# A change to a kernel

A Trainium2 kernel in Tile. Each change is traced through the code before it is run; then its result is given, and at the end why.

## The inputs

From the reference program:

~~~python
D_MODEL = 1024
BATCH = 1
SEQ = 256
DEPTH = 1
N_MEM = 256
EPS = 1e-6
GLA_HEADS = 4
GLA_DK = D_MODEL // 16
GLA_DV = D_MODEL // 8
GLA_RANK = 16
GLA_GATE_NORMALIZER = 16.0
GLA_CHUNK = 64
MOBA_HEADS = 4
MOBA_DH = D_MODEL // 16
MOBA_BLOCK = 256
MOBA_TOPK = 3
MOBA_QBLOCK = 128
MEM_HEADS = 4
MEM_DH = D_MODEL // 16
GLA_QK_W = GLA_HEADS * GLA_DK
GLA_V_W = GLA_HEADS * GLA_DV
MOBA_W = MOBA_HEADS * MOBA_DH
MEM_W = MEM_HEADS * MEM_DH
D_MIX = GLA_V_W + MOBA_W + MEM_W
IN_SPLITS = (GLA_QK_W, GLA_QK_W, GLA_V_W, GLA_V_W, GLA_RANK, MOBA_W, MOBA_W, MOBA_W, MEM_W)
D_IN = sum(IN_SPLITS)
N_GROUPS = 4
EXPERTS_PER_GROUP = 8
N_EXPERTS = N_GROUPS * EXPERTS_PER_GROUP
MOE_TOPK = 2
MOE_FF = D_MODEL // 2
MOE_BLOCK = 128
kernel_name = 'hymba_gla_moba_mem_hmoe_layer'
_drawn_inputs = setup_inputs
def setup_inputs(seed: int = 0) -> dict:
    key = jax.random.key(seed)
    ks = jax.random.split(key, 24)
    L = DEPTH
    def nrm(k, shape, fan_in):
        return jax.random.normal(k, shape, jnp.float32) * fan_in ** -0.5
    def gain(k, shape):
        return 1.0 + 0.02 * jax.random.normal(k, shape, jnp.float32)
    return {
        'x': jax.random.normal(ks[0], (BATCH, SEQ, D_MODEL), jnp.float32),
        'mem': jax.random.normal(ks[1], (BATCH, N_MEM, D_MODEL), jnp.float32),
        'attn_norm_g': gain(ks[2], (L, D_MODEL)),
        'mem_norm_g': gain(ks[3], (L, D_MODEL)),
        'w_in': nrm(ks[4], (L, D_MODEL, D_IN), D_MODEL),
        'w_gla_gk': nrm(ks[5], (L, GLA_RANK, GLA_QK_W), GLA_RANK),
        'b_gla_gk': 0.1 * jax.random.normal(ks[6], (L, GLA_QK_W), jnp.float32),
        'gla_out_norm_g': gain(ks[7], (L, GLA_DV)),
        'moba_q_norm_g': gain(ks[8], (L, MOBA_DH)),
        'moba_k_norm_g': gain(ks[9], (L, MOBA_DH)),
        'w_mem_kv': nrm(ks[10], (L, D_MODEL, 2 * MEM_W), D_MODEL),
        'mem_q_norm_g': gain(ks[11], (L, MEM_DH)),
        'mem_k_norm_g': gain(ks[12], (L, MEM_DH)),
        'w_out': nrm(ks[13], (L, D_MIX, D_MODEL), D_MIX),
        'ffn_norm_g': gain(ks[14], (L, D_MODEL)),
        'w_router_group': nrm(ks[15], (L, D_MODEL, N_GROUPS), D_MODEL),
        'b_router_group': 0.01 * jax.random.normal(ks[16], (L, N_GROUPS), jnp.float32),
        'w_router_expert': nrm(ks[17], (L, N_GROUPS, D_MODEL, EXPERTS_PER_GROUP), D_MODEL),
        'b_router_expert': 0.01 * jax.random.normal(ks[18], (L, N_GROUPS, EXPERTS_PER_GROUP), jnp.float32),
        'w_gate': nrm(ks[19], (L, N_EXPERTS, D_MODEL, MOE_FF), D_MODEL),
        'w_up': nrm(ks[20], (L, N_EXPERTS, D_MODEL, MOE_FF), D_MODEL),
        'w_down': nrm(ks[21], (L, N_EXPERTS, MOE_FF, D_MODEL), MOE_FF),
    }
def setup_inputs(seed=0):
    import zlib
    import numpy as np
    out = dict(_drawn_inputs(seed))
    spreads = {}
    factors = {'mem_norm_g': 8.0,
     'gla_out_norm_g': 25.131,
     'moba_q_norm_g': 29.929,
     'moba_k_norm_g': 29.432,
     'mem_q_norm_g': 8.0,
     'mem_k_norm_g': 8.0,
     'b_router_group': 62.178,
     'b_router_expert': 25.006,
     'b_gla_gk': 2.903,
     'ffn_norm_g': 8.0}
    for name, (base, spread) in spreads.items():
        noise = np.random.default_rng([zlib.crc32(name.encode()), seed]).standard_normal(out[name].shape)
        drawn = base * np.exp(spread * noise) if base else spread * noise
        out[name] = jnp.asarray(drawn.astype(out[name].dtype))
    for name, factor in factors.items():
        out[name] = (out[name] * factor).astype(out[name].dtype)
    return out
~~~

## The kernel

This version passes the check below. Parts that the changes do not touch are left out, as marked.

~~~python
from contextlib import ExitStack
import numpy as np
import concourse.bass as bass
import concourse.tile as tile
from concourse import mybir
from concourse.masks import make_identity
F32 = mybir.dt.float32
F32R = mybir.dt.float32r
BF16 = mybir.dt.bfloat16
I32 = mybir.dt.int32
U32 = mybir.dt.uint32
AF = mybir.ActivationFunctionType
# ... lines 13 to 15 left out
P = 128
T = 256
NT = T // P
D = 1024
KD = D // P
FF = 512
KF = FF // P
NE = 32
# ... lines 24 to 26 left out
NBLK = 16
EPS = 1e-6
BIG = 1e30
RING = 17
W4 = 4
LATE = 3
H4 = 4
SLOPES = [2.0 ** (-8.0 * (h + 1) / H4) for h in range(H4)]
def layer(tc, x, mem, attn_norm_g, mem_norm_g, w_in, w_gla_gk, b_gla_gk, gla_out_norm_g,
# ... lines 36 to 39 left out
    with ExitStack() as ctx:
        const = ctx.enter_context(tc.tile_pool(name="const", bufs=1))
        keep = ctx.enter_context(tc.tile_pool(name="keep", bufs=1))
        oh_pool = ctx.enter_context(tc.tile_pool(name="oh", bufs=2))
        ring = ctx.enter_context(tc.tile_pool(name="ring", bufs=RING))
        psum = ctx.enter_context(tc.tile_pool(name="psum", bufs=1, space=PSUM))
        fctx = ctx.enter_context(ExitStack())
        stage = fctx.enter_context(tc.tile_pool(name="stage", bufs=2))
        work = fctx.enter_context(tc.tile_pool(name="work", bufs=4))
        small = fctx.enter_context(tc.tile_pool(name="small", bufs=2))
        load = nc.sync.dma_start
        def bank(tag, name):
            return psum.tile([P, 512], F32, tag=tag, name=name, bufs=4 if tag == "mm" else 2)
        def slot(name, dtype=F32):
            return ring.tile([P, 2048], dtype, tag="chunk", name=name)
        def chunk(src, name, shape, v=None):
            v = slot(name) if v is None else v
            if len(shape) == 2:
                v = v.rearrange("p (a b) -> p a b", a=shape[0])
            else:
                v = v.rearrange("p (a b c) -> p a b c", a=shape[0], b=shape[1])
            load(out=v, in_=src)
            return v
        def load_rows(src, t, name):
# ... lines 64 to 73 stand in the diff
        nc.gpsimd.memset(mhalf, -0.5)
        hT = [slot(f"hT{n}", F32R).rearrange("p (a b) -> p a b", a=KD) for n in range(2)]
# ... lines 76 to 122 stand in the diff
        posm = keep.tile([P, NT, NE], F32, name="posm")
        gates = keep.tile([P, NT, NE], F32, name="gates")
        blk_pos = keep.tile([P, NT, NBLK], F32, name="blk_pos")
        blk_gate = keep.tile([P, NT, NBLK], F32, name="blk_gate")
        blk_e = keep.tile([P, NBLK], F32, name="blk_e")
        blk_n = keep.tile([P, 1], I32, name="blk_n")
        cur = keep.tile([P, 1], F32, name="cur")
        tot = keep.tile([P, NE], F32, name="tot")
        dec = keep.tile([P, 8], F32, name="dec")
        def batch_onehot(b):
            oh = oh_pool.tile([P, NT, EB, C], F32, name=f"oh{b}", tag="oh")
            nc.vector.tensor_tensor(oh, iota_s.unsqueeze(1).unsqueeze(1).to_broadcast([P, NT, EB, C]),
                                    posm[:, :, EB * b:EB * b + EB].unsqueeze(3).to_broadcast([P, NT, EB, C]),
                                    op=ALU.is_equal)
            return oh
        def rstd_of(ss, n, width, name):
            ms = small.tile([P, n], F32, name="ms_" + name, tag="ms")
            nc.vector.tensor_scalar(ms, ss, 1.0 / width, EPS, op0=ALU.mult, op1=ALU.add)
            r = small.tile([P, n], F32, name="rs_" + name, tag="rs")
            nc.gpsimd.tensor_tensor(r, ms, mhalf[:, 0:n], op=ALU.pow)
            return r
        def split(src, hi, lo):
            nc.scalar.copy(hi, src)
            nc.vector.tensor_tensor(lo, src, hi.bitcast(F32), op=ALU.subtract)
        PASSES = ((0, 0), (0, 1), (1, 0))
        def split_w(src, name):
            n = src.shape[1]
# ... lines 150 to 192 stand in the diff
                                compare_op=ALU.is_ge, fill=0)
        nc.gpsimd.memset(amask[0:64, 64:128], 0)
        ltri = const.tile([P, P], BF16, name="ltri")
        nc.gpsimd.memset(ltri, 1.0)
        nc.gpsimd.affine_select(out=ltri, in_=ltri, pattern=[[1, P]], base=-1, channel_multiplier=-1,
# ... lines 198 to 260 stand in the diff
            qn = work.tile([P, 512], F32, name="qn_" + name, tag="w2")[:, 0:64 * n]
            nc.scalar.activation(qn, ps, AF.Square)
            ss = small.tile([P, n], F32, name="ss_" + name, tag="ss")
            nc.vector.tensor_reduce(ss, qn.rearrange("p (a b) -> p a b", b=64), axis=AX.X, op=ALU.add)
            r = rstd_of(ss, n, 64, name)
            nc.vector.tensor_tensor(qn.rearrange("p (a b) -> p a b", b=64), ps.rearrange("p (a b) -> p a b", b=64),
                                    r.unsqueeze(2).to_broadcast([P, n, 64]), op=ALU.mult)
            return qn
        def heads_T(qns, n, g0, dst, name):
            for t, qn in enumerate(qns):
                pt = bank("tr", f"ptn_{name}{t}").rearrange("p (a b) -> p a b", a=4)
                for j in range(n // 2):
                    nc.tensor.transpose(pt[:, j], qn[:, P * j:P * j + P], ident)
                a = n // 4
                nc.vector.tensor_tensor(dst[:, :, P * t:P * t + P].rearrange("p (a b) c -> p a b c", a=a),
                                        pt[:, 0:n // 2].rearrange("p (a b) c -> p a b c", a=a),
                                        graw[:, g0:g0 + a].unsqueeze(2).unsqueeze(3).to_broadcast([P, a, 2, P]),
                                        op=ALU.mult)
# ... lines 279 to 342 stand in the diff
            else:
                for par in range(2):
                    nc.vector.tensor_reduce(nm[:, par:4:2], sc[par], axis=AX.X, op=ALU.max, negate=True)
                srcs = [sc[h % 2][:, h // 2] for h in range(H4)]
            nc.vector.tensor_scalar(nm, nm, 0.125, None, op0=ALU.mult)
            for h in range(H4):
                nc.scalar.activation(pe[:, h, 0:n], srcs[h], AF.Exp, bias=nm[:, h:h + 1], scale=0.125,
                                     accum_out=den[:, h:h + 1])
            rd = small.tile([P, 4], F32, name="rd_" + name, tag="rd")
            nc.vector.reciprocal(rd, den)
            for h in range(H4):
                nc.vector.tensor_scalar(pe[:, h, 0:n], pe[:, h, 0:n], rd[:, h:h + 1], None, op0=ALU.mult)
            for jb in range(n // P):
                pt = bank("tr", f"ptp_{name}{jb}").rearrange("p (a b) -> p a b", a=4)
                for h in range(H4):
                    nc.tensor.transpose(pt[:, h], pe[:, h, P * jb:P * jb + P], ident)
                nc.scalar.copy(pT[:, jb, :, P * t:P * t + P], pt)
        def scores(qT, kT, t, n, name):
            ps = [bank("at", f"ps_{name}{par}").rearrange("p (a b) -> p a b", a=2)[:, :, 0:n] for par in range(2)]
            for pr in range(2):
                for par in range(2):
                    s = slice(64 * par, 64 * par + 64)
                    nc.tensor.matmul(ps[par][:, pr], qT[s, pr, P * t:P * t + P], kT[s, pr, 0:n], start=True, stop=True)
            return ps
        def pv(vals, pT, causal, k0, name):
            for pr in range(2):
                po = bank("at", f"po_{name}{pr}")[:, 0:T]
                for jb in range(NT):
                    j0 = P * jb if causal else 0
                    for par in range(2):
                        h = 2 * pr + par
                        d = slice(64 * par, 64 * par + 64)
                        nc.tensor.matmul(po[d, j0:T], vals[:, jb, 64 * h:64 * h + 64], pT[:, jb, h, j0:T],
                                         start=(jb == 0), stop=(jb == 1), skip_group_check=True)
                split(po, mix[1][:, 0, k0 + pr], mix[1][:, 1, k0 + pr])
        mbP = keep.tile([P, NT, H4, T], F32, name="mbP", tag="xn")
# ... lines 379 to 390 stand in the diff
            po = bank("mm", f"po_g{t}")
            for h in range(H4):
                nc.tensor.matmul(po[:, P * h:P * h + P], aT[h % 2][:, 2 * t + h // 2], vg[:, t, P * h:P * h + P],
                                 start=(h == 0), stop=False, skip_group_check=True)
            for pr in range(2):
                for cc in range(2):
                    c = 2 * t + cc
                    if c > 0:
                        nc.tensor.matmul(po[64 * cc:64 * cc + 64, 256 * pr:256 * pr + 256],
                                         qd[:, pr, 64 * c:64 * c + 64], st[c][:, pr], start=False, stop=True,
                                         skip_group_check=True)
            po_g.append(po)
        on = [sg1[:, 512 + 512 * t:1024 + 512 * t] for t in range(NT)]
        for t in range(NT):
            sq = work.tile([P, 512], F32, name=f"sq_g{t}", tag="w2")
            nc.scalar.activation(sq, po_g[t], AF.Square)
            ss = small.tile([P, 4], F32, name=f"ss_g{t}", tag="ss")
            nc.vector.tensor_reduce(ss, sq.rearrange("p (a b) -> p a b", b=P), axis=AX.X, op=ALU.add)
            r = rstd_of(ss, 4, P, f"g{t}")
# ... lines 410 to 416 stand in the diff
            softmax_T(scores(mqT, mkT, t, T, f"mm{t}"), T, None, mmP, t, f"mm{t}")
        for t, ps in enumerate(proj(w_r, hT, "p_r")):
            rs = work.tile([P, 512], F32, name=f"rs{t}", tag="w2")
            nc.scalar.activation(rs, ps, AF.Silu)
            nc.vector.tensor_tensor(on[t], on[t], rs, op=ALU.mult)
            pt = bank("tr", f"pt_g{t}").rearrange("p (a b) -> p a b", a=4)
            for h in range(H4):
                nc.tensor.transpose(pt[:, h], on[t][:, P * h:P * h + P], ident)
            tg = work.tile([P, 4, P], F32, name=f"tg_g{t}", tag="w2")
            nc.scalar.activation(tg, pt, AF.Copy, scale=gno)
# ... lines 427 to 433 stand in the diff
            wp = split_w(w_o[(k // 2 + 2) % 4][:, k % 2:k % 2 + 1], name)
            for t in ts:
                for half in range(2):
                    for n, (a, b) in enumerate(PASSES):
                        nc.tensor.matmul(po[t][half], mix[k // 4][:, a, k % 4, P * t:P * t + P],
                                         wp[b][:, 0, 512 * half:512 * half + 512],
# ... lines 440 to 456 stand in the diff
            xT = stage.tile([P, KD, P], F32, name=f"xT{t}", tag="hi")
# ... lines 458 to 470 stand in the diff
            return v.to_broadcast([P, NT, n])
        iota_e2, iota_g2 = (v.unsqueeze(1).to_broadcast([P, NT, NE]) for v in (iota_e, iota_g))
        gm = sm_tile([P, NT, 8], "gm")
        gi = sm_tile([P, NT, 8], "gi", U32)
        for t in range(NT):
            nc.vector.max(gm[:, t], lg[:, t, 0:8])
            nc.vector.max_index(gi[:, t], gm[:, t], lg[:, t, 0:8])
# ... lines 478 to 482 left out
        nc.vector.scalar_tensor_tensor(le, pen, -BIG, lg[:, :, 8:40], op0=ALU.mult, op1=ALU.add)
# ... lines 484 to 495 left out
        nc.vector.tensor_tensor(sel, s0, s1, op=ALU.add)
        pp = bank("at", "pp")
        nc.tensor.matmul(pp[:, 0:32], ltri, sel[:, 0], start=True, stop=True)
        nc.tensor.matmul(pp[:, 32:64], ones, sel[:, 0], start=True, stop=False)
        nc.tensor.matmul(pp[:, 32:64], ltri, sel[:, 1], start=False, stop=True)
        nc.vector.scalar_tensor_tensor(posm, pp[:, 0:64].rearrange("p (a b) -> p a b", a=NT), 1.0, sel,
# ... lines 502 to 508 stand in the diff
        den = sm_tile([P, NT], "dng")
        ex4 = sm_tile([P, NT, 4], "ex4")
        exl = sm_tile([P, NT, NE], "exl")
        for t in range(NT):
            nc.scalar.activation(ex4[:, t], lg[:, t, 0:4], AF.Exp, bias=ng[:, t, 0:1], accum_out=den[:, t:t + 1])
            nc.scalar.activation(exl[:, t], le[:, t], AF.Exp, bias=ng[:, t, 1:2])
        nc.vector.tensor_tensor(exl, exl, sel, op=ALU.mult)
        den2 = sm_tile([P, NT], "den2")
        nc.vector.tensor_reduce(den2, exl, axis=AX.X, op=ALU.add)
        nc.vector.tensor_tensor(den2, den2, den, op=ALU.mult)
        nc.vector.reciprocal(den, den2)
        nc.vector.tensor_tensor(gates, exl, wide(den.unsqueeze(2), NE), op=ALU.mult)
        pt = bank("at", "ptot")
        nc.tensor.matmul(pt[:, 0:32], ones, sel[:, 0], start=True, stop=False)
# ... lines 523 to 530 stand in the diff
        def gather(oh, name):
            xg = ex.tile([P, KD, P], F32, name="xg_" + name, tag="xg", bufs=1)
            pgs = [bank("tr", f"pg_{name}{q}").rearrange("p (a b) -> p a b", a=4) for q in range(2)]
            for t in range(NT):
                for q in range(2):
                    for j in range(4):
                        nc.tensor.matmul(pgs[q][:, j], xn[:, t, 4 * q + j], oh[:, t], start=(t == 0 and j == 0),
                                         stop=(t == NT - 1), skip_group_check=True)
            for q in range(2):
                nc.vector.tensor_tensor(xg[:, 4 * q:4 * q + 4], pgs[q],
                                        g_ffn[:, 4 * q:4 * q + 4].unsqueeze(2).to_broadcast([P, 4, P]), op=ALU.mult)
            return xg
        def swiglu_T(pg, pu, name):
            sg = ex.tile([P, FF], F32, name="sg_" + name, tag="sg", bufs=1)
            nc.scalar.activation(sg, pg, AF.Silu)
            nc.vector.tensor_tensor(sg, sg, pu, op=ALU.mult)
            ph = bank("tr", "ph_" + name).rearrange("p (a b) -> p a b", a=4)
# ... lines 548 to 552 left out
        def spread(ohg, name):
            ps = bank("tr", "pst_" + name)[:, 0:T]
# ... lines 555 to 559 left out
        def combine(sT, pdn, name, cols):
# ... lines 561 to 563 left out
            for t in range(NT):
                pc = bank("at", f"pc_{name}{t}{cols}")[:, 0:n]
# ... lines 566 to 576 left out
        tiles = {}
# ... lines 578 to 600 left out
        def batch(b, final=False):
# ... lines 602 to 631 left out
            else:
                prefetch(len(loads))
                for c in range(8):
# ... lines 635 to 643 left out
                    if c in (3, 5, 6, 7):
                        c0 = {3: 0, 5: 4}.get(c, c) * P
# ... lines 646 to 648 left out
        def overflow_blocks():
# ... lines 650 to 662 left out
            shp = [P, NBLK, NE]
# ... lines 664 to 688 left out
        def overflow():
            nblk = nc.values_load(blk_n[0:1, 0:1], min_val=0, max_val=NBLK)
            with tc.For_i(0, nblk, 1):
# ... lines 692 to 715 left out
                for i in range(KD):
                    for w, ps in ((w_gate, pg), (w_up, pu)):
                        wt = ex.tile([P, 1, FF], F32, name="ovw", tag="y", bufs=2)
                        src = w[0, bass.ds(e, 1)].rearrange("e (p i) f -> p e i f", i=KD)
# ... lines 720 to 723 left out
                for i in range(KF):
                    for half in range(2):
                        wt = ex.tile([P, 1, FF], F32, name="ovw", tag="y", bufs=2)
                        src = w_down[0, bass.ds(e, 1)].rearrange("e (i p) n -> p e i n", p=P)
# ... lines 728 to 742 left out
def kernel(**inputs):
# ... lines 744 to 747 left out
    for name in _INS:
        a = np.ascontiguousarray(inputs[name])
        arrays[f"in_{name}_dram"] = a
        args.append(nc.dram_tensor(f"in_{name}_dram", a.shape, mybir.dt.from_np(a.dtype), kind="ExternalInput").ap())
    args.append(nc.dram_tensor("out_0_dram", (1, T, D), F32, kind="ExternalOutput").ap())
# ... lines 753 to 756 left out
~~~

## The check

Each version is built for the chip and then run in the instruction-level simulator with its race detector on. The run must end, and the outputs must be finite and agree with the reference within bounds. A version can fail by a data race, a semaphore race, a deadlock, NaN or inf, wrong values, a read of memory that it has not written, or a refusal by the build. The simulator fills memory that was never written with NaN and refuses most reads of bytes that still belong to an earlier tile. Tile gives a tile its slot at its first write; tiles of one tag take their slots in the order in which the code first writes them, while other ready work may be reordered; a deadlock over slots is found when the kernel is built.

## Change 1, to the kernel above

~~~diff
--- before.py
+++ after.py
@@ -64,10 +64,6 @@
             r = work.tile([P, D], F32, name=name, tag="w4", bufs=W4)
             load(out=r, in_=src[0, P * t:P * t + P])
             return r
-        def load_p8(src, name):
-            t = const.tile([P, KD], F32, name=name)
-            load(out=t, in_=src[0].rearrange("(p i) -> p i", i=KD))
-            return t
         ident = const.tile([P, P], F32, name="ident")
         make_identity(nc, ident)
         mhalf = const.tile([P, 8], F32, name="mhalf")
@@ -76,47 +72,57 @@
         memT = [slot(f"memT{n}", F32R).rearrange("p (a b) -> p a b", a=KD) for n in range(2)]
         sg0, sg1, sh0, sh1 = slot("sg0"), slot("sg1"), slot("sh0"), slot("sh1")
         mix = [slot(f"mix{n}", F32R).rearrange("p (a b c) -> p a b c", a=2, b=4) for n in range(2)]
-        nc.vector.memset(sg0, 0.0)
-        nc.vector.memset(sg1, 0.0)
-        for s in (sh0, sh1):
+        for s in (sg0, sg1, sh0, sh1):
             nc.gpsimd.memset(s[:, 0:1], 0.0)
         for s in [m[:, 0, 0, 0:2] for m in mix] + [m[:, 0, 0:2] for m in hT + memT]:
             nc.gpsimd.memset(s.bitcast(F32), 0.0)
-        win = w_in[0].rearrange("(p i) e -> p i e", i=KD)
+        win = w_in[0].rearrange("(i p) e -> p i e", p=P)
+        def win_half(src, c0, name, h):
+            return chunk(src[:, 4 * h:4 * h + 4, c0:c0 + 512], f"{name}{h}", (4, 512))
         def win_chunk(src, c0, name):
-            return [chunk(src[:, 4 * h:4 * h + 4, c0:c0 + 512], f"{name}{h}", (4, 512)) for h in range(2)]
+            return [win_half(src, c0, name, h) for h in range(2)]
+        def load_gain(g, name):
+            t = work.tile([P, D], F32, name=name, tag="gain", bufs=1)
+            load(out=t, in_=g[0:1, :].broadcast_to([P, D]))
+            return t
         x2 = keep.tile([P, NT, D], F32, name="x2")
-        for t in range(NT):
-            load(out=x2[:, t], in_=x[0, P * t:P * t + P])
-        g_attn = load_p8(attn_norm_g, "g_attn")
+        load(out=x2[:, 0], in_=x[0, 0:P])
+        g_attn = load_gain(attn_norm_g, "g_attn")
+        load(out=x2[:, 1], in_=x[0, P:T])
+        w_mb = win_chunk(win, 1552, "w_mb")
         wlr = const.tile([P, KD, 16], F32, name="wlr")
         load(out=wlr, in_=win[:, :, 1536:1552])
-        w_qk = win_chunk(win, 0, "w_qk")
-        wgk = work.tile([16, 256], F32, name="wgk", tag="w2")
+        w_qk = [win_half(win, 0, "w_qk", 0)]
+        mems = [load_rows(mem, 0, "mem0")]
+        w_qk.append(win_half(win, 0, "w_qk", 1))
+        wgk = sg0[0:16, 512:768]
         load(out=wgk, in_=w_gla_gk[0])
         bgk = const.tile([P, 2], F32, name="bgk")
         load(out=bgk, in_=b_gla_gk[0].rearrange("(n p) -> p n", p=P))
+        mems.append(load_rows(mem, 1, "mem1"))
+        g_mem = load_gain(mem_norm_g, "g_mem")
         graw = const.tile([P, 4], F32, name="graw")
         for c, g in enumerate((moba_q_norm_g, moba_k_norm_g, mem_q_norm_g, mem_k_norm_g)):
             for half in range(2):
-                load(out=graw[64 * half:64 * half + 64, c:c + 1], in_=g[0].rearrange("(p o) -> p o", o=1))
-        w_mb = win_chunk(win, 1552, "w_mb")
-        g_mem = load_p8(mem_norm_g, "g_mem")
+                nc.gpsimd.dma_start(out=graw[64 * half:64 * half + 64, c:c + 1], in_=g[0].rearrange("(p o) -> p o", o=1))
         w_v = win_chunk(win, 512, "w_v")
-        g_ffn = load_p8(ffn_norm_g, "g_ffn")
         gno = const.tile([P, 1], F32, name="gno")
         load(out=gno, in_=gla_out_norm_g[0].rearrange("(p o) -> p o", o=1))
+        g_ffn = const.tile([P, KD], F32, name="g_ffn")
+        load(out=g_ffn, in_=ffn_norm_g[0].rearrange("(p i) -> p i", i=KD))
+        w_kv = win_chunk(w_mem_kv[0].rearrange("(i p) e -> p i e", p=P), 0, "w_kv")
         wr = const.tile([P, KD, 40], F32, name="wr")
         nc.gpsimd.memset(wr[:, :, 4:8], 0.0)
-        load(out=wr[:, :, 0:4], in_=w_router_group[0].rearrange("(p i) g -> p i g", i=KD))
+        load(out=wr[:, :, 0:4], in_=w_router_group[0].rearrange("(i p) g -> p i g", p=P))
         for g in range(4):
-            load(out=wr[:, :, 8 + 8 * g:16 + 8 * g], in_=w_router_expert[0, g].rearrange("(p i) e -> p i e", i=KD))
+            load(out=wr[:, :, 8 + 8 * g:16 + 8 * g], in_=w_router_expert[0, g].rearrange("(i p) e -> p i e", p=P))
         br = const.tile([P, 40], F32, name="br")
         nc.gpsimd.memset(br[:, 4:8], -BIG)
         load(out=br[:, 0:4], in_=b_router_group[0:1, :].broadcast_to([P, 4]))
         load(out=br[:, 8:40], in_=b_router_expert.rearrange("l g e -> l (g e)").broadcast_to([P, 32]))
+        gfn = const.tile([P, KD], F32, name="gfn")
+        load(out=gfn, in_=ffn_norm_g[0].rearrange("(i p) -> p i", p=P))
         w_e = win_chunk(win, 2064, "w_e")
-        w_kv = win_chunk(w_mem_kv[0].rearrange("(p i) e -> p i e", i=KD), 0, "w_kv")
         w_r = win_chunk(win, 1024, "w_r")
         w_o = [chunk(w_out[0, 256 * c:256 * c + 256].rearrange("(k p) n -> p k n", p=P), f"w_o{c}", (2, D))
                for c in (2, 3, 0, 1)]
@@ -150,43 +156,35 @@
             parts = [stage.tile([P, n, 1024 // n], F32R, name=f"{name}_{k}", tag=k) for k in ("hi", "lo")]
             split(src, *parts)
             return parts
-        def norm(src, name):
+        def norm(src, g, name):
             junk = work.tile([P, D], BF16, name="junk_" + name, tag="w2")
             ss = small.tile([P, 1], F32, name="ss_" + name, tag="ss")
             nc.scalar.activation(junk, src, AF.Square, accum_out=ss)
             r = rstd_of(ss, 1, D, name)
-            xh = work.tile([P, KD, P], F32, name="xh_" + name, tag="w4", bufs=W4)
-            nc.vector.tensor_scalar(xh, src.rearrange("p (q i) -> p i q", i=KD), r, None, op0=ALU.mult)
+            xh = work.tile([P, D], F32, name="xh_" + name, tag="w4", bufs=W4)
+            nc.vector.scalar_tensor_tensor(xh, src, r, g, op0=ALU.mult, op1=ALU.mult)
             return xh
-        def norm_T(xh, t, g, dst, name):
+        def norm_T(xh, t, dst, name):
             for q in range(2):
                 pt = bank("tr", f"pt_{name}{q}").rearrange("p (a b) -> p a b", a=4)
                 for j in range(4):
-                    nc.tensor.transpose(pt[:, j], xh[:, 4 * q + j], ident)
-                tg = work.tile([P, 4, P], F32, name=f"tg_{name}{q}", tag="w2")
-                nc.vector.tensor_tensor(tg, pt, g[:, 4 * q:4 * q + 4].unsqueeze(2).to_broadcast([P, 4, P]), op=ALU.mult)
-                split(tg, *(d[:, 4 * q:4 * q + 4, P * t:P * t + P] for d in dst))
-        cmask = const.tile([P, 8, 64], BF16, name="cmask")
-        nc.vector.memset(cmask, 1.0)
-        nc.vector.memset(cmask[:, :, 0:1], 0.0)
-        wl = work.tile([P, KD, P], F32, name="wl", tag="w4", bufs=W4)
-        nc.vector.memset(wl, 0.0)
-        xhs = [norm(x2[:, t], f"x{t}") for t in range(NT)]
-        for t in range(NT):
-            norm_T(xhs[t], t, g_attn, hT, f"x{t}")
-        scr = const.tile([P, T], I32, name="scr")
+                    nc.tensor.transpose(pt[:, j], xh[:, 512 * q + P * j:512 * q + P * j + P], ident)
+                split(pt, *(d[:, 4 * q:4 * q + 4, P * t:P * t + P] for d in dst))
+        xhs = [norm(x2[:, t], g_attn, f"x{t}") for t in range(NT)]
+        for t in range(NT):
+            norm_T(xhs[t], t, hT, f"x{t}")
         def iota(dst, pattern, base=0, cm=0):
-            n = 1
-            for _, k in pattern:
-                n *= k
-            ti = scr[:, 0:n]
-            nc.gpsimd.iota(ti, pattern=pattern, base=base, channel_multiplier=cm)
-            nc.gpsimd.tensor_copy(dst, ti)
+            n = dst.bitcast(I32)
+            nc.gpsimd.iota(n, pattern=pattern, base=base, channel_multiplier=cm)
+            nc.gpsimd.tensor_copy(dst, n)
             return dst
         iota_s = iota(const.tile([P, C], F32, name="iota_s"), [[1, C]], base=1)
         iota_b = iota(const.tile([P, P], F32, name="iota_b"), [[1, P]], base=1)
         iota_e = iota(const.tile([P, NE], F32, name="iota_e"), [[1, NE]])
         iota_g = iota(const.tile([P, NE], F32, name="iota_g"), [[1, 4], [0, 8]])
+        rel = iota(const.tile([P, T], F32, name="rel"), [[-1, T]], base=P, cm=1)
+        nc.gpsimd.affine_select(out=rel, in_=rel, pattern=[[-1, T]], base=P, channel_multiplier=1,
+                                compare_op=ALU.is_ge, fill=BIG * 1e3)
         amask = const.tile([P, P], I32, name="amask")
         nc.gpsimd.memset(amask, 1)
         nc.gpsimd.affine_select(out=amask, in_=amask, pattern=[[1, P]], base=0, channel_multiplier=-1,
@@ -198,63 +196,15 @@
                                 compare_op=ALU.is_ge, fill=0.0)
         ones = const.tile([P, P], BF16, name="ones")
         nc.gpsimd.memset(ones, 1.0)
-        pqk = [bank("mm", f"pqk{n}").rearrange("p (a b) -> p a b", a=2) for n in range(2)]
-        for pc in range(4):
-            wp = split_w(w_qk[pc // 2][:, 2 * (pc % 2):2 * (pc % 2) + 2], f"wqk{pc}")
-            for ii in range(2):
-                i = 2 * pc + ii
-                for m in range(4):
-                    for n, (a, b) in enumerate(PASSES):
-                        nc.tensor.matmul(pqk[m // 2][:, m % 2], wp[b][:, ii, P * m:P * m + P], hT[a][:, i],
-                                         start=(i == 0 and n == 0 and m % 2 == 0), stop=(i == KD - 1 and n == 2),
-                                         skip_group_check=True)
-        nc.vector.tensor_copy(wl[:, :, 0:16], wlr)
-        wl2 = split_w(wl, "wl")
-        plr = bank("at", "plr")[:, 0:T]
-        for i in range(KD):
-            for n, (a, b) in enumerate(PASSES):
-                nc.tensor.matmul(plr, wl2[b][:, i], hT[a][:, i], start=(i == 0 and n == 0),
-                                 stop=(i == KD - 1 and n == 2))
-        lrT = work.tile([16, T], F32, name="lrT", tag="w2")
-        nc.scalar.copy(lrT, plr[0:16])
-        pz = bank("at", "pz").rearrange("p (a b) -> p a b", a=2)
-        for pr in range(2):
-            nc.tensor.matmul(pz[:, pr], wgk[:, P * pr:P * pr + P], lrT, start=True, stop=True)
-        pq, pk = pqk
-        shp = sh0.rearrange("p (n a b) -> p n a b", n=4, a=2)
-        zabs, gl = shp[:, 0], shp[:, 1]
-        for pr in range(2):
-            nc.scalar.activation(zabs[:, pr], pz[:, pr], AF.Abs, bias=bgk[:, pr:pr + 1])
-            nc.vector.tensor_scalar(gl[:, pr], pz[:, pr], bgk[:, pr:pr + 1], 0.0, op0=ALU.add, op1=ALU.min)
-        nc.scalar.activation(zabs, zabs, AF.Exp, scale=-1.0)
-        nc.scalar.activation(zabs, zabs, AF.Ln, bias=1.0)
-        nc.vector.tensor_tensor(gl, gl, zabs, op=ALU.subtract)
-        cumf, leftf = shp[:, 2], shp[:, 3]
-        cum = cumf.rearrange("p a (c b) -> p (a c) b", b=64)
-        left = leftf.rearrange("p a (c b) -> p (a c) b", b=64)
-        nc.vector.tensor_tensor_scan(cumf.rearrange("p a b -> p (a b)"), cmask.rearrange("p a b -> p (a b)"),
-                                     gl.rearrange("p a b -> p (a b)"), 0.0, op0=ALU.mult, op1=ALU.add)
-        e1 = work.tile([P, 2, T], F32, name="e1", tag="w2")
-        nc.scalar.activation(e1, cumf, AF.Exp, scale=1.0 / 16)
-        nc.vector.tensor_copy(dec, e1.rearrange("p a (c b) -> p (a c) b", b=64)[:, :, 63])
-        e2, e3 = zabs, gl
-        nc.scalar.activation(e2, cumf, AF.Exp, scale=-1.0 / 16)
-        nc.vector.tensor_tensor(left, cum[:, :, 63:64].to_broadcast([P, 8, 64]), cum, op=ALU.subtract)
-        nc.scalar.activation(e3, leftf, AF.Exp, scale=1.0 / 16)
-        qd, ki, ke = [
-            sg0[:, 512 * n:512 * n + 512].rearrange("p (a b) -> p a b", a=2) for n in range(3)]
-        nc.vector.scalar_tensor_tensor(qd, pq, 0.125, e1, op0=ALU.mult, op1=ALU.mult)
-        nc.vector.tensor_tensor(ki, pk, e2, op=ALU.mult)
-        nc.vector.tensor_tensor(ke, pk, e3, op=ALU.mult)
         def proj(wc, src, name):
             ps = [bank("mm", f"{name}{t}") for t in range(NT)]
-            for pc in range(4):
-                wp = split_w(wc[pc // 2][:, 2 * (pc % 2):2 * (pc % 2) + 2], f"{name}w{pc}")
-                for ii in range(2):
-                    i = 2 * pc + ii
-                    for t in range(NT):
+            for h in range(2):
+                wps = [split_w(wc[h][:, 2 * c:2 * c + 2], f"{name}w{h}{c}") for c in range(2)]
+                for t in range(NT):
+                    for ii in range(4):
+                        i = 4 * h + ii
                         for n, (a, b) in enumerate(PASSES):
-                            nc.tensor.matmul(ps[t], src[a][:, i, P * t:P * t + P], wp[b][:, ii],
+                            nc.tensor.matmul(ps[t], src[a][:, i, P * t:P * t + P], wps[ii // 2][b][:, ii % 2],
                                              start=(i == 0 and n == 0), stop=(i == KD - 1 and n == 2))
             return ps
         def head_norm(ps, n, name):
@@ -279,64 +229,80 @@
         mbT = sh1[:, 0:1024].rearrange("p (a b) -> p a b", a=4)
         vg = sh1[:, 1024:2048].rearrange("p (a b) -> p a b", a=NT)
         mbn = [head_norm(ps, 8, f"mb{t}") for t, ps in enumerate(proj(w_mb, hT, "p_mb"))]
-        for t in range(NT):
-            norm_T(norm(load_rows(mem, t, f"mem{t}"), f"m{t}"), t, g_mem, memT, f"m{t}")
-        for t, ps in enumerate(proj(w_v, hT, "p_v")):
-            nc.scalar.copy(vg[:, t], ps)
+        wl = [stage.tile([P, KD, 16], F32R, name=f"wl_{k}", tag=k) for k in ("hi", "lo")]
+        split(wlr, *wl)
+        plr = bank("at", "plr")[:, 0:32].rearrange("p (a b) -> p a b", a=NT)
+        for t in range(NT):
+            for i in range(KD):
+                for n, (a, b) in enumerate(PASSES):
+                    nc.tensor.matmul(plr[:, t], hT[a][:, i, P * t:P * t + P], wl[b][:, i],
+                                     start=(t == 0 and i == 0 and n == 0), stop=(i == KD - 1 and n == 2),
+                                     skip_group_check=True)
+        lr = small.tile([P, NT, 16], F32, name="lr", bufs=1)
+        nc.scalar.copy(lr, plr)
+        ptl = bank("tr", "pt_lr")[0:16, 0:T]
+        for t in range(NT):
+            nc.tensor.transpose(ptl[:, P * t:P * t + P], lr[:, t], ident)
+        lrT = work.tile([16, T], F32, name="lrT", tag="w2")
+        nc.scalar.copy(lrT, ptl)
+        pz = bank("at", "pz").rearrange("p (a b) -> p a b", a=2)
+        for pr in range(2):
+            nc.tensor.matmul(pz[:, pr], wgk[:, P * pr:P * pr + P], lrT, start=True, stop=True)
+        cmask = sg0[:, 0:512]
+        nc.gpsimd.memset(cmask, 1.0)
+        nc.gpsimd.memset(cmask.rearrange("p (a b) -> p a b", b=64)[:, :, 0:1], 0.0)
+        shp = sh0.rearrange("p (n a b) -> p n a b", n=4, a=2)
+        zabs, gl = shp[:, 0], shp[:, 1]
+        for pr in range(2):
+            nc.scalar.activation(zabs[:, pr], pz[:, pr], AF.Abs, bias=bgk[:, pr:pr + 1])
+            nc.vector.tensor_scalar(gl[:, pr], pz[:, pr], bgk[:, pr:pr + 1], 0.0, op0=ALU.add, op1=ALU.min)
+        nc.scalar.activation(zabs, zabs, AF.Exp, scale=-1.0)
+        nc.scalar.activation(zabs, zabs, AF.Ln, bias=1.0)
+        nc.vector.tensor_tensor(gl, gl, zabs, op=ALU.subtract)
+        cumf, leftf = shp[:, 2], shp[:, 3]
+        cum = cumf.rearrange("p a (c b) -> p (a c) b", b=64)
+        left = leftf.rearrange("p a (c b) -> p (a c) b", b=64)
+        nc.vector.tensor_tensor_scan(cumf.rearrange("p a b -> p (a b)"), cmask, gl.rearrange("p a b -> p (a b)"),
+                                     0.0, op0=ALU.mult, op1=ALU.add)
+        e1 = work.tile([P, 2, T], F32, name="e1", tag="w2")
+        nc.scalar.activation(e1, cumf, AF.Exp, scale=1.0 / 16)
+        nc.vector.tensor_copy(dec, e1.rearrange("p a (c b) -> p (a c) b", b=64)[:, :, 63])
+        e2, e3 = zabs, gl
+        nc.scalar.activation(e2, cumf, AF.Exp, scale=-1.0 / 16)
+        nc.vector.tensor_tensor(left, cum[:, :, 63:64].to_broadcast([P, 8, 64]), cum, op=ALU.subtract)
+        nc.scalar.activation(e3, leftf, AF.Exp, scale=1.0 / 16)
+        pqk = [bank("mm", f"pqk{n}").rearrange("p (a b) -> p a b", a=2) for n in range(2)]
+        for pc in range(4):
+            wp = split_w(w_qk[pc // 2][:, 2 * (pc % 2):2 * (pc % 2) + 2], f"wqk{pc}")
+            for ii in range(2):
+                i = 2 * pc + ii
+                for m in range(4):
+                    for n, (a, b) in enumerate(PASSES):
+                        nc.tensor.matmul(pqk[m // 2][:, m % 2], wp[b][:, ii, P * m:P * m + P], hT[a][:, i],
+                                         start=(i == 0 and n == 0 and m % 2 == 0), stop=(i == KD - 1 and n == 2),
+                                         skip_group_check=True)
+        pq, pk = pqk
+        qd, ki, ke = [
+            sg0[:, 512 * n:512 * n + 512].rearrange("p (a b) -> p a b", a=2) for n in range(3)]
+        nc.vector.scalar_tensor_tensor(qd, pq, 0.125, e1, op0=ALU.mult, op1=ALU.mult)
+        nc.vector.tensor_tensor(ki, pk, e2, op=ALU.mult)
+        nc.vector.tensor_tensor(ke, pk, e3, op=ALU.mult)
+        zero = nc.gpsimd.memset
+        zero(sg0[:, 1536:2048], 0.0)
+        for c in range(4):
+            zero(sg1[:, 512 * c:512 * c + 512], 0.0)
+        for t in range(NT):
+            norm_T(norm(mems[t], g_mem, f"m{t}"), t, memT, f"m{t}")
         heads_T(mbn, 8, 0, mbT, "mb")
-        ken = left.rearrange("p a b -> p (a b)").rearrange("p (a b c) -> p a b c", a=NT, b=2)
-        pt = bank("tr", "pt_ke").rearrange("p (a b) -> p a b", a=4)
-        for t in range(NT):
-            for pr in range(2):
-                nc.tensor.transpose(pt[:, 2 * t + pr], ke[:, pr, P * t:P * t + P], ident)
-        nc.scalar.copy(ken.rearrange("p a b c -> p (a b) c"), pt)
-        aT = [s.rearrange("p (a b) -> p a b", a=4) for s in (sg0[:, 1536:2048], sg1[:, 0:512])]
-        pa = [bank("at", f"pa{par}").rearrange("p (a b) -> p a b", a=4) for par in range(2)]
-        for t in range(NT):
-            for pr in range(2):
-                for par in range(2):
-                    s = slice(64 * par, 64 * par + 64)
-                    nc.tensor.matmul(pa[par][:, 2 * t + pr], ki[s, pr, P * t:P * t + P], qd[s, pr, P * t:P * t + P],
-                                     start=True, stop=True)
-        for par in range(2):
-            nc.vector.copy_predicated(aT[par], amask.unsqueeze(1).to_broadcast([P, 4, P]), pa[par])
-        st = [None] + [sg1[:, 512 * c:512 * c + 512].rearrange("p (a b) -> p a b", a=2) for c in (1, 2, 3)]
-        pd = [bank("mm", f"pd{c}").rearrange("p (a b) -> p a b", a=2) for c in range(3)]
-        for cs in ((0, 1), (2,)):
-            for pr in range(2):
-                for c in cs:
-                    s = slice(64 * (c % 2), 64 * (c % 2) + 64)
-                    nc.tensor.matmul(pd[c][:, pr], ken[s, c // 2, pr], vg[s, c // 2, 256 * pr:256 * pr + 256],
-                                     start=True, stop=True)
-        for c in range(3):
-            for pr in range(2):
-                for par in range(2):
-                    d = slice(64 * par, 64 * par + 64)
-                    f = slice(P * par, P * par + P)
-                    if c == 0:
-                        nc.vector.tensor_copy(st[1][d, pr, f], pd[c][d, pr, f])
-                    else:
-                        nc.vector.scalar_tensor_tensor(
-                            st[c + 1][d, pr, f], st[c][d, pr, f], dec[d, 4 * pr + c:4 * pr + c + 1],
-                            pd[c][d, pr, f], op0=ALU.mult, op1=ALU.add)
-        vb = zabs.rearrange("p a b -> p (a b)").rearrange("p (a b) -> p a b", a=NT)
-        mqT = gl
-        mqn = []
-        for t, ps in enumerate(proj(w_e, hT, "p_e")):
-            nc.scalar.copy(vb[:, t], ps[:, 0:256])
-            mqn.append(head_norm(ps[:, 256:512], 4, f"mq{t}"))
         def softmax_T(sc, n, mask_t, pT, t, name):
             nm = small.tile([P, 4], F32, name="nm_" + name, tag="nm")
             den = small.tile([P, 4], F32, name="den_" + name, tag="den")
             pe = work.tile([P, 4, T], F32, name="pe_" + name, tag="w4", bufs=W4)
             if mask_t is not None:
                 sm = pe
-                rel = work.tile([P, T], F32, name=f"rel{t}", tag="w2")
-                iota(rel, [[-1, T]], base=P * t, cm=1)
-                nc.gpsimd.affine_select(out=rel, in_=rel, pattern=[[-1, T]], base=P * t, channel_multiplier=1,
-                                        compare_op=ALU.is_ge, fill=BIG * 1e3)
+                rl = rel[:, T - n:T]
                 for h in range(H4):
-                    nc.vector.scalar_tensor_tensor(sm[:, h, 0:n], rel[:, 0:n], -8.0 * SLOPES[h],
+                    nc.vector.scalar_tensor_tensor(sm[:, h, 0:n], rl, -8.0 * SLOPES[h],
                                                    sc[h % 2][:, h // 2], op0=ALU.mult, op1=ALU.add)
                 nc.vector.tensor_reduce(nm, sm[:, :, 0:n], axis=AX.X, op=ALU.max, negate=True)
                 srcs = [sm[:, h, 0:n] for h in range(H4)]
@@ -379,12 +345,56 @@
         for t in range(NT):
             n = P * (t + 1)
             softmax_T(scores(mbT[:, 0:2], mbT[:, 2:4], t, n, f"mb{t}"), n, t, mbP, t, f"mb{t}")
+        for t, ps in enumerate(proj(w_v, hT, "p_v")):
+            nc.scalar.copy(vg[:, t], ps)
+        ken = left.rearrange("p a b -> p (a b)").rearrange("p (a b c) -> p a b c", a=NT, b=2)
+        pt = bank("tr", "pt_ke").rearrange("p (a b) -> p a b", a=4)
+        for t in range(NT):
+            for pr in range(2):
+                nc.tensor.transpose(pt[:, 2 * t + pr], ke[:, pr, P * t:P * t + P], ident)
+        nc.scalar.copy(ken.rearrange("p a b c -> p (a b) c"), pt)
+        aT = [s.rearrange("p (a b) -> p a b", a=4) for s in (sg0[:, 1536:2048], sg1[:, 0:512])]
+        pa = [bank("at", f"pa{par}").rearrange("p (a b) -> p a b", a=4) for par in range(2)]
+        for t in range(NT):
+            for pr in range(2):
+                for par in range(2):
+                    s = slice(64 * par, 64 * par + 64)
+                    nc.tensor.matmul(pa[par][:, 2 * t + pr], ki[s, pr, P * t:P * t + P], qd[s, pr, P * t:P * t + P],
+                                     start=True, stop=True)
+        for par in range(2):
+            nc.vector.copy_predicated(aT[par], amask.unsqueeze(1).to_broadcast([P, 4, P]), pa[par])
+        st = [None] + [sg1[:, 512 * c:512 * c + 512].rearrange("p (a b) -> p a b", a=2) for c in (1, 2, 3)]
+        pd = [bank("mm", f"pd{c}").rearrange("p (a b) -> p a b", a=2) for c in range(3)]
+        for cs in ((0, 1), (2,)):
+            for pr in range(2):
+                for c in cs:
+                    s = slice(64 * (c % 2), 64 * (c % 2) + 64)
+                    nc.tensor.matmul(pd[c][:, pr], ken[s, c // 2, pr], vg[s, c // 2, 256 * pr:256 * pr + 256],
+                                     start=True, stop=True)
+        for c in range(3):
+            for pr in range(2):
+                for par in range(2):
+                    d = slice(64 * par, 64 * par + 64)
+                    f = slice(P * par, P * par + P)
+                    if c == 0:
+                        nc.vector.tensor_copy(st[1][d, pr, f], pd[c][d, pr, f])
+                    else:
+                        nc.vector.scalar_tensor_tensor(
+                            st[c + 1][d, pr, f], st[c][d, pr, f], dec[d, 4 * pr + c:4 * pr + c + 1],
+                            pd[c][d, pr, f], op0=ALU.mult, op1=ALU.add)
         mkT = cumf
         mv = ken.rearrange("p a b c -> p a (b c)")
         mkn = []
         for t, ps in enumerate(proj(w_kv, memT, "p_kv")):
             nc.scalar.copy(mv[:, t], ps[:, 256:512])
             mkn.append(head_norm(ps[:, 0:256], 4, f"mk{t}"))
+        heads_T(mkn, 4, 3, mkT, "mk")
+        vb = zabs.rearrange("p a b -> p (a b)").rearrange("p (a b) -> p a b", a=NT)
+        mqT = gl
+        mqn = []
+        for t, ps in enumerate(proj(w_e, hT, "p_e")):
+            nc.scalar.copy(vb[:, t], ps[:, 0:256])
+            mqn.append(head_norm(ps[:, 256:512], 4, f"mq{t}"))
         heads_T(mqn, 4, 2, mqT, "mq")
         po_g = []
         for t in range(NT):
@@ -410,7 +420,6 @@
             nc.vector.tensor_tensor(on[t].rearrange("p (a b) -> p a b", b=P),
                                     po_g[t].rearrange("p (a b) -> p a b", b=P),
                                     r.unsqueeze(2).to_broadcast([P, 4, P]), op=ALU.mult)
-        heads_T(mkn, 4, 3, mkT, "mk")
         pv(vb, mbP, True, 0, "mb")
         mmP = keep.tile([P, NT, H4, T], F32, name="mmP", tag="xn")
         for t in range(NT):
@@ -427,7 +436,7 @@
             split(tg, *(mix[0][:, n, :, P * t:P * t + P] for n in range(2)))
         pv(mv, mmP, False, 2, "mm")
         xn = keep.tile([P, NT, KD, P], F32, name="xn", tag="xn")
-        nc.vector.tensor_tensor(wr, wr, g_ffn.unsqueeze(2).to_broadcast([P, KD, 40]), op=ALU.mult)
+        nc.vector.tensor_tensor(wr, wr, gfn.unsqueeze(2).to_broadcast([P, KD, 40]), op=ALU.mult)
         lg = small.tile([P, NT, 40], F32, name="lg", bufs=1)
         po = [[bank("mm", f"p_o{t}{half}") for half in range(2)] for t in range(NT)]
         def out_proj(k, ts, name):
@@ -440,17 +449,14 @@
                                          start=(k == 4 and n == 0), stop=(k == 3 and n == 2))
         for k in (4, 5, 6, 7, 0, 1, 2, 3):
             out_proj(k, range(NT), f"wo{k}")
-        xps, rss = [], []
-        for t in range(NT):
-            xp = work.tile([P, KD, P], F32, name=f"xp{t}", tag="w4", bufs=W4)
+        rss = []
+        for t in range(NT):
             ssh = small.tile([P, 2], F32, name=f"ssh{t}", tag="ssh")
             for half in range(2):
-                c = slice(512 * half, 512 * half + 512)
-                dst = xp[:, :, 64 * half:64 * half + 64]
-                nc.vector.tensor_tensor(dst, po[t][half].rearrange("p (q i) -> p i q", i=KD),
-                                        x2[:, t, c].rearrange("p (q i) -> p i q", i=KD), op=ALU.add)
-                junk = work.tile([P, KD, 64], F32, name=f"junk2_{t}{half}", tag="w2")
-                nc.scalar.activation(junk, dst, AF.Square, accum_out=ssh[:, half:half + 1])
+                xs = x2[:, t, 512 * half:512 * half + 512]
+                nc.vector.tensor_tensor(xs, xs, po[t][half], op=ALU.add)
+                junk = work.tile([P, 512], F32, name=f"junk2_{t}{half}", tag="w2")
+                nc.scalar.activation(junk, xs, AF.Square, accum_out=ssh[:, half:half + 1])
             ss = small.tile([P, 1], F32, name=f"ss2_{t}", tag="ss")
             nc.vector.tensor_tensor(ss, ssh[:, 0:1], ssh[:, 1:2], op=ALU.add)
             rss.append(rstd_of(ss, 1, D, f"f{t}"))
@@ -458,13 +464,12 @@
             for q in range(2):
                 pt = bank("tr", f"pt_f{t}{q}").rearrange("p (a b) -> p a b", a=4)
                 for j in range(4):
-                    nc.tensor.transpose(pt[:, j], xp[:, 4 * q + j], ident)
+                    nc.tensor.transpose(pt[:, j], x2[:, t, 512 * q + P * j:512 * q + P * j + P], ident)
                 (nc.vector.tensor_copy, nc.scalar.copy)[q](xT[:, 4 * q:4 * q + 4], pt)
             pl = bank("at", f"pl{t}")[:, 0:40]
             for i in range(KD):
                 nc.tensor.matmul(pl, xT[:, i], wr[:, i], start=(i == 0), stop=(i == KD - 1))
             nc.vector.scalar_tensor_tensor(lg[:, t], pl, rss[t], br, op0=ALU.mult, op1=ALU.add)
-            xps.append(xp)
         def sm_tile(shape, name, dtype=F32):
             return small.tile(shape, dtype, name=name, bufs=1)
         def wide(v, n):
@@ -502,7 +507,7 @@
                                        op0=ALU.add, op1=ALU.mult)
         oh0 = batch_onehot(0)
         for t in range(NT):
-            nc.scalar.activation(xn[:, t], xps[t], AF.Copy, scale=rss[t])
+            nc.scalar.activation(xn[:, t], x2[:, t].rearrange("p (q i) -> p i q", i=KD), AF.Copy, scale=rss[t])
         ng = sm_tile([P, NT, 2], "ng")
         nc.vector.tensor_scalar(ng[:, :, 0:1], gm[:, :, 0:1], -1.0, None, op0=ALU.mult)
         nc.vector.tensor_scalar(ng[:, :, 1:2], em[:, :, 0:1], -1.0, None, op0=ALU.mult)
@@ -523,8 +528,6 @@
         nc.tensor.matmul(pt[:, 0:32], ones, sel[:, 1], start=False, stop=True)
         nc.vector.tensor_copy(tot, pt[:, 0:32])
         nc.vector.memset(cur, 0.0)
-        for t in range(NT):
-            nc.gpsimd.tensor_copy(x2[:, t].rearrange("p (q i) -> p i q", i=KD), xps[t])
         fctx.close()
         late = ctx.enter_context(tc.tile_pool(name="late", bufs=LATE))
         ex = ctx.enter_context(tc.tile_pool(name="ex", bufs=2))
~~~

### Trace

1. Hunks in order.
- `load_p8` removed.
- Full memsets of `sg0`, `sg1` shrink to column 0. `win`, `w_kv`, `wr` go to `(i p)` layout. New tag `gain` in `work` (bufs=1), new `gfn`. `wgk` moves into `sg0[0:16, 512:768]`. `mems` load early on tag `w4`. `graw` loads go to gpsimd. Ring order becomes w_mb, w_qk, w_v, w_kv, w_e, w_r, w_o.
- `norm` takes the gain; `norm_T` splits straight from a `tr` bank; `iota` runs in place; constant `rel` is added.
- The GLA gate block moves; `proj` holds two `split_w` results at once (tags `hi`, `lo`).
- New `wl`, `plr` (`at`), `lr`, `ptl` (`tr`), `cmask` in `sg0[:, 0:512]`, late zeroing of `sg0`/`sg1`.
- The softmax reads `rel[:, T - n:T]`.
- GLA attention and `p_e` move after the MoBA softmax; `heads_T(mkn…)` moves up.
- `wr` scaled by `gfn`; residual added in place in `x2`; `xn` read from `x2`; copy-back removed.

2. Layout. With `(i p)`, slice i of a weight holds rows d = 128i + p. `norm_T` transposes `xh[:, 512*q + P*j : +P]`, d = 128(4q+j) + p, into `hT[:, 4q+j]`. The two agree for `win`, `w_kv` and `wlr`. The router's `xT` is transposed from `x2` the same way, and `wr` and `gfn` are both `(i p)`. `xn` uses `"p (q i) -> p i q"`, so `xn[t, i, q]` is d = 8q + i, which fits `g_ffn` and `w_gate` in `(p i)`. `x2` ends in natural order, as the removed copy-back left it.

3. `rel`. The iota gives 128 + p − j. For t=0, n=128: columns 128..255, k = j − 128, value p − k, filled where negative. For t=1, n=256: all columns, value 128 + p − k. Both equal the old `base=P * t` values. In-place `tensor_copy(dst, n)` has identical source and destination bytes, and each element is read before it is written. Whether the builder accepts an exact alias is not printed.

4. Ring tag `chunk`, 17 slots. Ten long-lived tiles take slots by the column-0 memsets (sg0, sg1, sh0, sh1, two mix, two hT, two memT). That leaves 7. First writes: w_mb0/1, w_qk0/1, w_v0/1, w_kv0 fill them. w_kv1 waits for w_mb0, w_e0 for w_mb1, w_e1 for w_qk0, w_r0 for w_qk1, and the w_o tiles for w_v and w_kv. Do those releases need a load issued after the blocked one? p_mb needs x, `g_attn`, w_mb. The pqk matmuls need `wlr`, `wgk`, `bgk` only through the `hi`/`lo` order, and all are loaded earlier. No cycle forms there.

5. Tag `gain`, one slot. `g_mem` waits for `g_attn` to release, which happens after both x norms. Those write xh tiles on `w4`, so step 6 matters.

6. Tag `w4`, 4 slots. Code order of first writes: mem0, mem1, xh_x0, xh_x1, exactly four. The x norms run and `g_attn` frees. xh_m0 and xh_m1 take the xh_x slots after the hT transposes. pe_mb0 and pe_mb1 take the mem slots once the mem norms have read them. pe_mm follow after the releases. The count is tight but sufficient.

7. Tag `w2`, 4 slots. Order: junk_x0, junk_x1, qn_mb0, qn_mb1, lrT, e1, junk_m0, junk_m1. The qn_mb pair is held until `heads_T(mbn…)`. lrT frees after `pz`, and e1 frees after `qd`. junk_m0 takes lrT's slot, and junk_m1 follows junk_m0 or e1. At most four are live. `heads_T(mbn)` needs `tr` banks after the mem `norm_T`, which depends only on these. Later mk0/1 free at the moved `heads_T(mkn…)` before mq0/1 are needed.

8. Tags `hi`/`lo`, 2 slots each. `proj` holds w00 and w01 live together, exactly 2. w10 waits for w00's last reader, at t=1, ii=1, which belongs to h=0 and precedes any h=1 matmul. `wl` waits for p_mb's release. That closes.

9. PSUM flags. `proj`: one bank per t, `start` at i=0, n=0 only. `plr`: `start` only at t=0, i=0, n=0, on all four quadrants. The Trainium skill, PSUM — Partial Sum Buffer, states that such a matmul clears the bits of the whole bank, so the t=1 columns 16..31 overwrite at their first matmul and then accumulate. The columns are disjoint, so the sum is right. `mm` tag: p_mb (2), pqk (2), p_v (2), pd (3), p_kv, p_e, po_g, each released by readers that come earlier than the next need.

10. New operands. `wl[b][:, i]` is an F32R moving operand with N=16, written by `split` as F32R. `ptl[:, P * t:P * t + P]` is a [16, 128] fp32 transpose output from `lr[:, t]`, with a 128-wide `ident`, and it starts at partition 0. `split(pt, …)`: ScalarE reads the bank, then VectorE reads it with `hi` as a dependency, so they do not collide; there is one PSUM input. The gpsimd `graw` DMAs are plain DRAM to SBUF copies. `wgk` and `lrT` both sit on partitions 0..15. Limits on an F32R matmul of N=16: the Trainium skill does not say.

11. First writers after the memsets shrank. `cmask` is written in full before the scan, and `qd` overwrites it after the scan reads it. `wgk` is overwritten by `ki` after `pz` reads it. `ke` writes 1024..1535. `aT[0]` (1536..2047) and all of `sg1` are zeroed before `copy_predicated` and the `st` writes, so the off-diagonal `st` blocks are zero. `on` overwrites `sg1[512:1536]` after the po_g reads.

12. `sh0` reuse. `ken` overwrites `left` after e3. `mv` overwrites `ken` after `pd`. `mkT` overwrites `cumf` after e1, e2 and `left`. `vb` and `mqT` overwrite e2 and e3 after `ki` and `ke`. Code order puts each read first, and Tile tracks these within one tile. `mbT` is written by `heads_T(mbn)` before the scores; `vg` before `pd`.

13. SBUF. Added per partition: `gain` 4096 B, `rel` 1024, `gfn` 32, `lr` 128, total 5280. Removed: `scr` 1024, `cmask` 1024, two gain tiles 64, total 2112. Net growth is about 3.2 KiB. The ring is 136 KiB, `w4` 16, `w2` 8, stage 16, `x2` 8, `xn` 8, `gain` 4, which gives 196 KiB before const, small, `oh` and the routing tiles. `C` and `EB` are left out, so the total cannot be formed, and it lies near the 208 KiB limit.

14. Weighing. No printed line shows a certain fault. The possible ones are a build refusal for SBUF space or the N=16 F32R matmul, or a slot cycle on the exactly filled tags. The riskiest new access is the read of `sg1` and `sg0[:, 1536:2048]` by the GLA matmuls, closed by `zero(sg1[:, 512 * c:512 * c + 512], 0.0)` and `zero(sg0[:, 1536:2048], 0.0)`. The forecast is a pass, with real doubt on space.

Verdict before the run: it passes the check (chance of passing: 62 in 100).

### Result

The version passed the check.

## Why change 1 passed

A near version deadlocked:

~~~text
DeadlockException: Deadlock detected!
Tile p_mbw10_hi_295 (needed by I-297, InstTensorCopy from kernel.py::151) is waiting for a slot of tag 'hi' of pool 'stage' (bufs=2); all of that tag's slots are held by p_mbw00_hi_263, p_mbw01_hi_267.
Tile xh_x0_197 (needed by I-198, InstTensorScalarPtr from kernel.py::165) is waiting for a slot of tag 'w4' of pool 'work' (bufs=4); all of that tag's slots are held by g_attn_108, g_mem_129, mem0_119, mem1_127.
[cut]
~~~

From that version to this one (the hunks that bear on the fault; 7 others are left out):

~~~diff
--- before.py
+++ after.py
@@ -83,5 +83,5 @@
             return [win_half(src, c0, name, h) for h in range(2)]
         def load_gain(g, name):
-            t = work.tile([P, D], F32, name=name, tag="w4", bufs=W4)
+            t = work.tile([P, D], F32, name=name, tag="gain", bufs=1)
             load(out=t, in_=g[0:1, :].broadcast_to([P, D]))
             return t
~~~

The tightest place is tag `w4` of pool `work`, four slots. The change loads `mem0` and `mem1` there early, and `norm` allocates `xh` under the same tag. The line that keeps it right is in `load_gain`: `tag="gain", bufs=1`. First writes on `w4` are then mem0, mem1, xh_x0, xh_x1, exactly four. `g_attn` is released after both x norms, and `g_mem` takes its slot. xh_m0 and xh_m1 follow once `norm_T` has read the xh_x tiles.

The near version had `tag="w4", bufs=W4` in that line. Code order filled the tag with g_attn, mem0, mem1 and g_mem, the four holders that the message names for `xh_x0_197`. Each is released only by `scalar_tensor_tensor(xh, src, r, g, ...)`, which itself needs a fifth `w4` slot. The rule comes from the code and the check's statement on slots: a tile takes its slot at its first write and keeps it to its last access.

The `hi` line of the message is likely a consequence. `p_mbw00_hi_263` and `p_mbw01_hi_267` are read by matmuls that need `hT`, which needs xh_x0. This version also holds two `hi` tiles in `proj`, and passes because `hT` gets written. On the chip: not run.

The trace in hindsight. Steps 5 and 6 decided it; step 14 ranked the zeroing as riskiest, while the near run points at `w4`.

Step 4 is false twice, harmlessly. "the w_o tiles for w_v and w_kv" skips w_r1: in release order w_r1 follows w_v0, and the four w_o follow w_v1, w_kv0, w_kv1 and a `memT` tile, which `p_kv` reads last. "need `wlr`, `wgk`, `bgk` only through the `hi`/`lo` order": only `wlr` is split into those tags; `wgk` feeds `pz`, `bgk` the gate.

Step 13 rested on left-out `C` and `EB`, step 3 on unprinted builder behaviour. The net growth in step 13 is also slightly off: 5280 − 2112 is 3168 B, about 3.1 KiB and not 3.2. The pass settles SBUF space, the N=16 F32R matmul and the in-place `iota` for build and simulator only.

To carry over. When a change hoists loads into a pool tag or adds a long-lived operand to one, list the tag's first writes in code order against `bufs`. Check that an instruction whose output uses the tag still finds a slot while its own inputs hold theirs.
